# A change to a kernel

A Trainium2 kernel in raw Bass for eight cores. Each change is traced through the code before it is run; then its result is given, and at the end why.

## The inputs

From the reference program:

~~~python
D_MODEL = 1024
BATCH = 8
SEQ = 8192
DEPTH = 2
DEC_BATCH = 32
DEC_SEQ = 64
PAST_LEN = 4096
CHUNK = 64
MLP_CHUNK = 128
HEAD_DIM = 64
D_A = 512
N_HEADS_A = D_A // HEAD_DIM
D_B = 256
POOL_WINDOWS = (2, 4, 8, 16)
N_POOL_GROUPS = len(POOL_WINDOWS)
POOL_GROUP_DIM = D_B // N_POOL_GROUPS
POOL_STATE = max(POOL_WINDOWS) - 1
D_C = 256
N_HEADS_C = D_C // HEAD_DIM
CONV_W = 3
D_MIX = D_A + D_B + D_C
D_IN = 2 * D_A + D_B + 3 * D_C
D_FF = -(-8 * D_MODEL // (3 * 256)) * 256
ALPHA = (2 * DEPTH) ** 0.25
BETA = (8 * DEPTH) ** -0.25
LN_EPS = 1e-5
kernel_name = 'hybrid_stream_gmlp_pool_shortconv_step'
def setup_inputs(seed: int = 0) -> dict:
    key = jax.random.key(seed)
    ks = jax.random.split(key, 24)
    f32 = jnp.float32
    nrm = lambda k, shp, sc: jax.random.normal(k, shp, f32) * sc
    return {
        'x_prompt': nrm(ks[0], (BATCH, SEQ, D_MODEL), 1.0),
        'x_sample': nrm(ks[1], (DEC_BATCH, DEC_SEQ, D_MODEL), 1.0),
        'state_pool': nrm(ks[2], (DEPTH, DEC_BATCH, POOL_STATE, D_B), 1.0),
        'state_conv': nrm(ks[3], (DEPTH, DEC_BATCH, CONV_W - 1, D_C), 1.0),
        'ln_mix_g': 1.0 + nrm(ks[4], (DEPTH, D_MODEL), 0.02),
        'ln_mix_b': nrm(ks[5], (DEPTH, D_MODEL), 0.02),
        'w_in': nrm(ks[6], (DEPTH, D_MODEL, D_IN), D_MODEL ** -0.5),
        'v_norm_g': 1.0 + nrm(ks[7], (DEPTH, D_A), 0.02),
        'v_norm_b': nrm(ks[8], (DEPTH, D_A), 0.02),
        'w_spatial': nrm(ks[9], (DEPTH, N_HEADS_A, MLP_CHUNK, MLP_CHUNK), MLP_CHUNK ** -0.5),
        'b_spatial': 1.0 + nrm(ks[10], (DEPTH, N_HEADS_A, MLP_CHUNK), 0.02),
        'w_pool': nrm(ks[11], (DEPTH, N_POOL_GROUPS, POOL_GROUP_DIM, POOL_GROUP_DIM), POOL_GROUP_DIM ** -0.5),
        'pool_scale': 1.0 + nrm(ks[12], (DEPTH, D_B), 0.1),
        'conv_w': nrm(ks[13], (DEPTH, CONV_W, D_C), CONV_W ** -0.5),
        'w_out': nrm(ks[14], (DEPTH, D_MIX, D_MODEL), BETA * D_MIX ** -0.5),
        'ln_ffn_g': 1.0 + nrm(ks[15], (DEPTH, D_MODEL), 0.02),
        'ln_ffn_b': nrm(ks[16], (DEPTH, D_MODEL), 0.02),
        'w_gate': nrm(ks[17], (DEPTH, D_MODEL, D_FF), D_MODEL ** -0.5),
        'w_up': nrm(ks[18], (DEPTH, D_MODEL, D_FF), D_MODEL ** -0.5),
        'w_down': nrm(ks[19], (DEPTH, D_FF, D_MODEL), BETA * D_FF ** -0.5),
    }
~~~

## The kernel

This version passes the check below. Parts that the changes do not touch are left out, as marked.

~~~python
import contextlib
import numpy as np
import concourse.bass as bass
import concourse.mybir as mybir
from concourse.bass_utils import run_bass_kernel_spmd
F32 = mybir.dt.float32
F16 = mybir.dt.float16
AF = mybir.ActivationFunctionType
ALU = mybir.AluOpType
D = 1024
DFF = 2816
NFC = 22
# ... lines 13 to 16 left out
LEAD = 4
# ... lines 18 to 22 left out
    def __init__(self, sem, step=1):
        self.sem = sem
# ... lines 25 to 27 left out
    def up(self, key):
        self.n += self.step
        self.table[key] = self.n
        return self.step
# ... lines 32 to 37 left out
    def wait_ge(self, sig, key):
        v = sig.at(key)
        if self.seen.get(sig, 0) < v:
            self.seen[sig] = v
            self.eng.wait_ge(sig.sem, v)
# ... lines 43 to 47 left out
class Banks:
# ... lines 49 to 52 left out
    def take(self, gate, key, sig, sigkey, bank=None):
        b = self.n % 8 if bank is None else bank
        self.n = b + 1
        if self.gone[b] is not None:
            gate.wait_ge(*self.gone[b])
        self.gone[b] = (sig, sigkey)
        self.where[key] = b
        return b
# ... lines 61 to 68 left out
def make_blocks():
    blocks = []
    for bi in range(NB):
        subs = []
# ... lines 73 to 81 left out
def unit_tables():
    first = [("V", 0), ("V", 1)] + [("F", n) for n in ("xb", "gc", "h", "u01", "u23", "gb")] + [("O", j) for j in range(4)]
# ... lines 84 to 94 left out
def build():
# ... lines 96 to 105 left out
    ln_mix_g = din("ln_mix_g", [2, D]); ln_mix_b = din("ln_mix_b", [2, D])
# ... lines 107 to 138 left out
    wpbd = sb("wpbd", [128, 4, 128], F16)
    bmat = sb("bmat", [128, 8, 128], F32)
    idf = sb("idf", [128, 128], F32)
    idb = sb("idb", [128, 128], F16)
    cst_sb = sb("cst_sb", [128, 34], F32)
# ... lines 144 to 153 left out
    ps = nc.alloc_psum_tensor("ps", [128, 8, 512], F32)
    vng, vnb = vgb[:, 0, :], vgb[:, 1, :]
    g16, b16 = vgb[:, 0, :].bitcast(F16), vgb[:, 1, :].bitcast(F16)
# ... lines 157 to 161 left out
    xbuf = carve(0, 1056).rearrange("p (j t) -> p j t", j=2)
    pscr = carve(1056, 1056).rearrange("p (j t) -> p j t", j=2)
    zbuf = carve(2112, 1032).rearrange("p (j t) -> p j t", j=2)
    ybuf = carve(3144, 1024).rearrange("p (j t) -> p j t", j=2)
    ctmp = carve(4168, 1024).rearrange("p (j t) -> p j t", j=2)
    diff = hid[:, SC0 + 2 * 5192:SC0 + 2 * 5704].rearrange("p (j t) -> p j t", j=2)
    sttm = carve(5704, 256)
    sttm2 = carve(5960, 256)
    tl = carve(6216, 136).rearrange("p (j t) -> p j t", j=2)
# ... lines 171 to 208 left out
        si, c = (2, cc - 8) if cc >= 8 else divmod(cc, 4)
# ... lines 210 to 229 left out
    for bi in range(NB):
        for l, st in ((0, "in"), (0, "mix"), (0, "ffn"), (1, "mix")):
# ... lines 232 to 235 left out
    tiles0 = [(j, sub["si"], fh) for j in range(NJ) for sub in blocks[0] for fh in range(2)]
    with contextlib.ExitStack() as es:
# ... lines 238 to 240 left out
        pool_mm, state_mm, tail_mm, ws_mm, w_free = [sig(n) for n in ("pool_mm", "state_mm", "tail_mm", "ws_mm", "w_free")]
        ffn_cast, xb_head, xb_copy, z_head, z_copy = [sig(n) for n in ("ffn_cast", "xb_head", "xb_copy", "z_head", "z_copy")]
        conv_sc, pool_out, silu_out, sq_out, var_out, tail_copy, tail_out = [
            sig(n) for n in ("conv_sc", "pool_out", "silu_out", "sq_out", "var_out", "tail_copy", "tail_out")]
        set_act, ws_copy, vn_copy, ctail_ok, ptail_ok, c1_ok, xhat_ok = [
            sig(n) for n in ("set_act", "ws_copy", "vn_copy", "ctail_ok", "ptail_ok", "c1_ok", "xhat_ok")]
        v_stat, v_mean, v_cent, v_norm, z_mul = [sig(n) for n in ("v_stat", "v_mean", "v_cent", "v_norm", "z_mul")]
        psum_dve, diff_ok, conv_add_dve, z_bias, cat_u, cat_b, hid_ok = [
# ... lines 249 to 252 left out
        v_eps, v_rs, l_rs, l_nmr, res_g, res_mix, psum_pool, conv_add_pool = [
# ... lines 254 to 261 left out
        vnp_in, lnp_in, id_in, st_in, st2_in, cst_in, wsA_in, wsB_in, wp_in, gb16_in, stage_out = [
# ... lines 263 to 290 left out
        def unit_cast_job(m):
# ... lines 292 to 296 left out
            if k[0] == "F":
                c0 = {"xb": 1024, "gc": 1536, "h": 1792, "u01": 0, "u23": 256, "gb": 1280}[k[1]]
# ... lines 299 to 313 left out
        def seg(ap2d, nseg):
            return ap2d.rearrange("p (s q) -> p s q", s=nseg)
        class Geo:
            def __init__(self, sub):
                self.sample = sub["kind"] == "s"
                self.nch, self.c0, self.si = sub["nch"], sub["c0"], sub["si"]
                self.T, self.t0 = sub["nch"] * 128, sub["c0"] * 128
                self.nseg, self.seglen = (4, 64) if self.sample else (1, 512)
                self.var = 1 if self.sample else 0
                self.LP, self.LC = self.nseg * (15 + self.seglen), self.nseg * (2 + self.seglen)
                self.tails = self.sample or sub["last"]
                self.first = sub["first"]
            def xb_seg(self, j):
                return seg(xbuf[:, j, 0:self.LP], self.nseg)
            def z_seg(self, j):
                return seg(zbuf[:, j, 0:self.LC], self.nseg)
            def xb_valid(self, j):
                return self.xb_seg(j)[:, :, 15:]
            def z_valid(self, j, off=2):
                return self.z_seg(j)[:, :, off:off + self.seglen]
        def subkeys(bi, l, si):
            if si > 0:
                return bi, l, si - 1
            p = 2 * bi + l
            if p == 0:
                return None
            pb, pl = divmod(p - 1, 2)
            return pb, pl, len(blocks[pb]) - 1
        def gu_end(bi, l):
            return (bi, l, NJ - 1, 2, 1, 1) if bi == 0 else (bi, l, NJ - 1, "P4", 1)
        def pe_program(pe, banks):
# ... lines 345 to 349 left out
            def f_group(bi, l, G, name, j, un, freer):
                wu = unit(2 * bi + l, ("F", un)).rearrange("p (k n) -> p k n", k=8)
                key = (bi, l, G.si, name, j)
                b = banks.take(g, key, freer, key)
                jj = j % 2
                for kc in range(7):
# ... lines 356 to 361 stand in the diff
                    for l in range(2):
                        b = banks.take(g, ("ws", var, l), ws_copy, (var, l))
                        for h in range(7):
                            pe.transpose(out=psb(b)[:, h, :], in_=src_h[:, l * 8 + h, :], identity=idb[:])
                        pe.transpose(out=psb(b)[:, 7, :], in_=src_h[:, l * 8 + 7, :], identity=idb[:]).then_inc(ws_mm.sem, ws_mm.up((var, l)))
            def product(key, b, wt, mov, opens):
                for kc in range(4):
                    mm = pe.matmul(ps[:, b, :], lhsT=wt[:, kc, :], rhs=mov[:, kc, :], start=(opens and kc == 0), stop=(kc == 3),
                                   skip_group_check=True)
                mm.then_inc(g_mm.sem, g_mm.up(key))
            def first_products(bi, l, j, pair):
                wl = unit(2 * bi + l, ("L", j)).rearrange("p (w k n) -> p w k n", w=2, k=8)
                K = (bi, l, j)
                for w in range(2):
                    b = banks.take(g, ("A",) + K + (w,), hid_ok if w else silu_out, K + ("11",), bank=pair + w)
                    product(K + ("P1", w), b, wl[:, w, 0:4, :], A11, True)
            def second_products(bi, l, j):
                wl = unit(2 * bi + l, ("L", j)).rearrange("p (w k n) -> p w k n", w=2, k=8)
                K = (bi, l, j)
                for w in range(2):
                    g.wait_ge(c1_ok, K + (w,))
                    product(K + ("P2", w), banks.of(("A",) + K + (w,)), wl[:, w, 4:8, :], A12, False)
# ... lines 384 to 409 left out
            g.wait_ge(set_act, "idb")
            for bi in range(NB):
                subs = blocks[bi]
                chs = chunks_of(bi)
                for l in range(2):
                    p = 2 * bi + l
                    for sub in subs:
                        G = Geo(sub)
                        for c in range(G.nch):
                            cc = G.c0 + c
                            w0 = unit(p, ("V", 0)).rearrange("p (k n) -> p k n", k=4)
                            w1 = unit(p, ("V", 1)).rearrange("p (k n) -> p k n", k=4)
                            n = in_use(bi, l, cc)
                            g.wait_ge(xt_in[n % 4], n)
                            b = banks.take(g, ("v", bi, l, cc), v_cent, (bi, l, cc))
                            xc = xT_chunk(cc)
# ... lines 426 to 431 stand in the diff
                            f_group(bi, l, G, "gc", j, "gc", z_copy)
                        if G.sample:
                            g.wait_ge(st_in, l)
                            g.wait_ge(st2_in, l)
                            for j in range(2):
                                b = banks.take(g, ("sp", l, j), xb_head, (bi, l, G.si, j))
                                pe.matmul(ps[:, b, 0:60], lhsT=stin[0:60, 0, j * 128:(j + 1) * 128], rhs=idf[0:60, 0:60],
                                          start=True, stop=True).then_inc(state_mm.sem, state_mm.up((l, 0, j)))
                                b = banks.take(g, ("sc", l, j), z_head, (bi, l, G.si, j))
                                pe.matmul(ps[:, b, 0:8], lhsT=stin[0:8, 1, j * 128:(j + 1) * 128], rhs=idf[0:8, 0:8],
                                          start=True, stop=True).then_inc(state_mm.sem, state_mm.up((l, 1, j)))
                        for j in range(2):
# ... lines 444 to 456 stand in the diff
                            g.wait_ge(vn_copy, (bi, l, G.c0 + G.nch - 1))
                        else:
                            g.wait_ge(v_norm, (bi, l, G.c0 + G.nch - 1))
                        for j in range(4):
                            b = banks.take(g, ("z", bi, l, G.si, j), z_bias, (bi, l, G.si, j))
                            for c in range(G.nch):
                                for hh in range(2):
                                    h = 2 * j + hh
                                    sx = (l * 2 + G.var) * 8 + h
                                    mm = pe.matmul(ps[hh * 64:(hh + 1) * 64, b, c * 128:(c + 1) * 128],
                                                   lhsT=vn(G.c0 + c)[:, h * 64:(h + 1) * 64], rhs=wsT[:, sx, :], start=True, stop=True)
                                    if c == G.nch - 1 and hh == 1:
# ... lines 469 to 479 stand in the diff
                        g.wait_ge(cat_u, (bi, l, sub["si"], "u", 3))
                        g.wait_ge(cat_b, (bi, l, sub["si"], "gb", 1))
                        g.wait_ge(pool_out, (bi, l, sub["si"], 1))
                        for k in range(8):
                            wk = unit(p, ("O", k // 2)).rearrange("p (k n) -> p k n", k=2)[:, k % 2, :]
                            for hf in range(2):
                                mm = pe.matmul(ps[:, b + hf, :], lhsT=cat(k, cc * 128, (cc + 1) * 128), rhs=wk[:, hf * 512:(hf + 1) * 512],
                                               start=(k == 0), stop=(k == 7))
                            if k == 7:
# ... lines 489 to 494 stand in the diff
                                G = Geo(sub)
                                if j == 0:
                                    for c in range(G.nch):
                                        n = xb_use[bi, l, "mix", G.c0 + c]
                                        g.wait_ge(xt_in[n % 4], n)
                                for fh in range(2):
                                    for w in range(2):
                                        wr = unit(p, ("R", j, w)).rearrange("p (h k n) -> p h k n", h=2, k=8)
                                        key = (bi, l, j, G.si, fh, w)
                                        b = banks.take(g, ("g", key), hid_ok if w else silu_out, (bi, l, j, G.si, fh))
                                        for kc in range(8):
                                            mm = pe.matmul(ps[:, b, 0:G.T], lhsT=wr[:, fh, kc, :], rhs=xh(G.si)[:, kc, :],
                                                           start=(kc == 0), stop=(kc == 7))
                                        mm.then_inc(g_mm.sem, g_mm.up(key))
                    else:
# ... lines 510 to 513 left out
                        for j in range(LEAD):
                            first_products(bi, l, j, pairs[j])
                        for j in range(LEAD):
# ... lines 517 to 521 left out
                    for i, (sub, c, cc) in enumerate(chs):
                        b = banks.take_two(g, ("d", bi, l, cc), res_add, (bi, l, 1, cc))
                        for k in range(NFC):
# ... lines 525 to 535 left out
                            elif k % 2 == 1 and i == len(chs) - 1:
                                mm.then_inc(w_free.sem, w_free.up(unit_no(p, ("D", k // 2))))
        def act_program(act, banks):
# ... lines 539 to 544 left out
            def variance(bi, l, part, cc):
                N = (bi, l, part, cc)
                g.wait_ge(sq_out, N)
                act.activation(out=lvar[:, cc:cc + 1], in_=lsq[:, cc:cc + 1], func=AF.Identity, bias=epst[:, 0:1],
                               scale=1.0 / D).then_inc(var_out.sem, var_out.up(N))
# ... lines 550 to 559 left out
            def c1_copy(bi, l, j, w):
# ... lines 561 to 565 left out
                act.copy(out=c1buf(j, w), in_=ps[:, banks.of(("A",) + K + (w,)), :]).then_inc(c1_ok.sem, c1_ok.up(K + (w,)))
            def silu11(bi, l, j):
# ... lines 568 to 571 left out
                act.activation(out=s11buf[j % 2], in_=ps[:, banks.of(("A",) + K + (0,)), :], func=AF.Silu).then_inc(silu_out.sem, silu_out.up(K + ("11",)))
# ... lines 573 to 580 left out
            for bi in range(NB):
                subs = blocks[bi]
                chs = chunks_of(bi)
                n_ch = len(chs)
                for l in range(2):
                    for sub in subs:
# ... lines 587 to 614 left out
                                xb_copy.sem, xb_copy.up(S + ("xb", j)))
# ... lines 616 to 642 left out
                            act.copy(out=wpbd[:], in_=stP).then_inc(set_act.sem, set_act.up("wpbd"))
# ... lines 644 to 655 left out
                        for j in range(2):
                            act.activation(out=seg(ybuf[:, j, 0:G.T], G.nseg), in_=G.z_valid(j, 0), func=AF.Copy,
                                           scale=cw[:, l, j, 0:1]).then_inc(conv_sc.sem, conv_sc.up(S + (j, 0)))
                            for k in (1, 2):
                                if j == 1:
                                    g.wait_ge(cadd, S + (0, k))
                                act.activation(out=seg(ctmp[:, k - 1, 0:G.T], G.nseg), in_=G.z_valid(j, k), func=AF.Copy,
                                               scale=cw[:, l, j, k:k + 1]).then_inc(conv_sc.sem, conv_sc.up(S + (j, k)))
                        if G.tails:
                            for j in range(2):
                                act.copy(out=seg(tl[:, j, 0:15 * G.nseg], G.nseg), in_=G.xb_seg(j)[:, :, G.seglen:G.seglen + 15])
                                act.copy(out=seg(tl[:, j, 60:60 + 2 * G.nseg], G.nseg),
                                         in_=G.z_seg(j)[:, :, G.seglen:G.seglen + 2]).then_inc(tail_copy.sem, tail_copy.up(S + (j,)))
                            for o, m, dst in ((0, 15 * G.nseg, sttm), (60, 2 * G.nseg, sttm2)):
                                g.wait_ge(tail_mm, S + (o,))
                                act.copy(out=dst[0:m, :], in_=ps[0:m, banks.of(("tail",) + S + (o,)), 0:256]).then_inc(
                                    tail_out.sem, tail_out.up(S + (o,)))
                        for j in range(2):
                            g.wait_ge(pool_mm, S + (j,))
                            act.activation(out=cat(4 + j, G.t0, G.t0 + G.T), in_=ps[:, banks.of(("pm",) + S + (j,)), 0:G.T], func=AF.Identity,
                                           scale=pscale[:, l, j:j + 1]).then_inc(pool_out.sem, pool_out.up(S + (j,)))
# ... lines 677 to 718 left out
                    for i, (sub, c, cc) in enumerate(chs):
                        if l == 0 and i >= 1:
                            cast(bi, l, chs[i - 1][2])
                        square(bi, l, 1, cc)
                        variance(bi, l, 1, cc)
        def dve_program(dve, banks):
            g = Gate(dve)
            rw = cst_sb[:, 0:2]
            msk = cst_sb[:, 2:4]
            dve.memset(mhalf[:], -0.5)
            dve.memset(epst[:], EPS)
            dve.memset(ptail[:], 0.0)
# ... lines 731 to 737 stand in the diff
                if bi == 0 and l == 0 and G.si == 0:
                    g.wait_ge(cst_in, "all")
                if G.sample:
                    g.wait_ge(xb_head, S + (1,))
                    g.wait_ge(v_out, l)
# ... lines 743 to 784 stand in the diff
                g.wait_ge(d_mm if part else o_mm, (bi, l, cc))
                if part:
                    g.wait_ge(res_mix, (bi, l, cc))
                elif l == 0:
# ... lines 789 to 792 left out
                dve.scalar_tensor_tensor(out=xres[:, cc, :], in0=xres[:, cc, :], scalar=ALPHA, in1=ps[:, b:b + 2, :].rearrange("p a b -> p (a b)"),
                                         op0=ALU.mult, op1=ALU.add, accum_out=lsum[:, cc:cc + 1]).then_inc(res_add.sem, res_add.up(N))
                g.wait_ge(res_add, N)
                dve.tensor_scalar_mul(out=lneg[:, cc:cc + 1], in0=lsum[:, cc:cc + 1], scalar1=-1.0 / D).then_inc(res_neg.sem, res_neg.up(N))
            def mix_norm(bi, l, cc):
                n = xb_use[bi, l, "mix", cc]
                xn = xbf[:, n % 4, :]
                g.wait_ge(l_rs, (bi, l, 0, cc))
                g.wait_ge(xt_in[n % 4], n - 4)
                if cc == 0:
                    g.wait_ge(gb16_in, 2 * bi + l)
                    if bi == 0:
                        g.wait_ge(state_mm, (l, 1, 1))
                dve.tensor_scalar(out=xn, in0=xres[:, cc, :], scalar1=lneg[:, cc:cc + 1], scalar2=lrs[:, cc:cc + 1],
                                  op0=ALU.add, op1=ALU.mult).then_inc(nrm_step.sem, nrm_step.up((n, 0)))
                g.wait_ge(nrm_step, (n, 0))
                dve.tensor_tensor(out=xn, in0=xn, in1=g16, op=ALU.mult).then_inc(nrm_step.sem, nrm_step.up((n, 1)))
                g.wait_ge(nrm_step, (n, 1))
                dve.tensor_tensor(out=xn, in0=xn, in1=b16, op=ALU.add).then_inc(mix_cast.sem, mix_cast.up(n))
            def x_sums(bi, l, c):
                K = (bi, l, c)
                for q in (c, c + 4):
                    n = xb_use[bi, l, "mix", q]
                    g.wait_ge(xt_in[n % 4], n)
                cs = slice(c * 128, (c + 1) * 128)
                dve.tensor_tensor(out=S3[:, :, cs], in0=A11[:, :, cs], in1=S1[:, :, cs], op=ALU.subtract).then_inc(x_sum.sem, x_sum.up(K + (0,)))
                g.wait_ge(x_sum, K + (0,))
                dve.tensor_tensor(out=S1[:, :, cs], in0=S1[:, :, cs], in1=A22[:, :, cs], op=ALU.add).then_inc(x_sum.sem, x_sum.up(K + (1,)))
                g.wait_ge(x_sum, K + (1,))
                dve.tensor_tensor(out=S2[:, :, cs], in0=S1[:, :, cs], in1=A11[:, :, cs], op=ALU.subtract).then_inc(x_sum.sem, x_sum.up(K + (2,)))
                g.wait_ge(x_sum, K + (2,))
                dve.tensor_tensor(out=S4[:, :, cs], in0=A12[:, :, cs], in1=S2[:, :, cs], op=ALU.subtract).then_inc(x_sum.sem, x_sum.up(K + (3,)))
            def weight_sums(l, j):
# ... lines 826 to 828 left out
                for w in range(2):
# ... lines 830 to 834 left out
                    dve.tensor_tensor(out=t1, in0=b12, in1=b11, op=ALU.subtract).then_inc(t_sum.sem, t_sum.up((l, j, w, 1)))
                    dve.tensor_tensor(out=t3, in0=b22, in1=b12, op=ALU.subtract).then_inc(t_sum.sem, t_sum.up((l, j, w, 3)))
                    g.wait_ge(t_sum, (l, j, w, 1))
                    dve.tensor_tensor(out=t2, in0=b22, in1=t1, op=ALU.subtract).then_inc(t_sum.sem, t_sum.up((l, j, w, 2)))
                    g.wait_ge(t_sum, (l, j, w, 2))
                    dve.tensor_tensor(out=t4, in0=b21, in1=t2, op=ALU.subtract).then_inc(t_sum.sem, t_sum.up((l, j, w, 4)))
            def hid11(bi, l, j):
                K = (bi, l, j)
                g.wait_ge(silu_out, K + ("11",))
                g.wait_ge(g_mm, K + ("P2", 1))
                dve.tensor_tensor(out=hidv(bi, j, 0, 512), in0=s11buf[j % 2], in1=ps[:, banks.of(("A",) + K + (1,)), :], op=ALU.mult).then_inc(
                    hid_ok.sem, hid_ok.up(K + ("11",)))
            def rest(bi, l, j):
                K = (bi, l, j)
                def add_x0(w):
# ... lines 850 to 854 left out
                    dve.tensor_tensor(out=x0buf(w), in0=ps[:, banks.of(("B",) + K + (w,)), :], in1=c1buf(j, w), op=ALU.add).then_inc(x0_ok.sem, x0_ok.up(K + (w,)))
                def add_x1(w):
                    g.wait_ge(g_mm, K + ("P5", w))
                    g.wait_ge(x0_ok, K + (w,))
                    dve.tensor_tensor(out=c1buf(j, w), in0=ps[:, banks.of(("B",) + K + (w,)), :], in1=c1buf(j, w), op=ALU.add).then_inc(x1_ok.sem, x1_ok.up(K + (w,)))
                def add_22(w):
# ... lines 861 to 865 left out
                    dve.tensor_tensor(out=up_buf["22"] if w else c22g, in0=ps[:, banks.of(("D",) + K + (w,)), :], in1=c1buf(j, w), op=ALU.add).then_inc(
                        c22_ok.sem, c22_ok.up(K + (w,)))
                def add_12(w):
# ... lines 869 to 872 left out
                    dve.tensor_tensor(out=up_buf["12"] if w else c1buf(j, 0), in0=ps[:, banks.of(("C",) + K + (w,)), :], in1=c1buf(j, w), op=ALU.add).then_inc(
                        c12_ok.sem, c12_ok.up(K + (w,)))
                def add_21(w):
# ... lines 876 to 878 left out
                    dve.tensor_tensor(out=up_buf["21"] if w else x0buf(0), in0=ps[:, banks.of(("D",) + K + (w,)), :], in1=x0buf(w), op=ALU.add).then_inc(
                        c21_ok.sem, c21_ok.up(K + (w,)))
                def gated(q, okay):
# ... lines 882 to 885 left out
                    dve.tensor_tensor(out=hidv(bi, f, t0, t0 + 512), in0=silu_buf[q], in1=up_buf[q], op=ALU.mult).then_inc(
# ... lines 887 to 902 left out
            for bi in range(NB):
                subs = blocks[bi]
                chs = chunks_of(bi)
                for l in range(2):
                    for sub in subs:
# ... lines 908 to 911 left out
                        for c in range(0, G.nch, 2):
                            for q in (c, c + 1):
                                K = (bi, l, G.c0 + q)
                                g.wait_ge(v_mm, K)
                                dve.bn_stats(out=vst[:, q % 2, :], in_=ps[:, banks.of(("v",) + K), :]).then_inc(v_stat.sem, v_stat.up(K))
                                g.wait_ge(v_stat, K)
                                dve.bn_aggr(out=vmv[:, G.c0 + q, :], in_=vst[:, q % 2, :]).then_inc(v_mean.sem, v_mean.up(K))
                            for q in (c, c + 1):
                                K = (bi, l, G.c0 + q)
# ... lines 921 to 927 left out
                                dve.scalar_tensor_tensor(out=sscr[:, q % 2, :], in0=ps[:, banks.of(("v",) + K), :], scalar=vmv[:, G.c0 + q, 0:1],
                                                         in1=vng, op0=ALU.subtract, op1=ALU.mult).then_inc(v_cent.sem, v_cent.up(K))
                            for q in (c, c + 1):
                                cc = G.c0 + q
                                K = (bi, l, cc)
                                g.wait_ge(v_cent, K)
                                g.wait_ge(v_rs, (bi, l, G.c0 + c + 1))
                                if G.si == 0 and c == 0 and not (bi == 0 and l == 0):
                                    pb, pl = divmod(2 * bi + l - 1, 2)
                                    g.wait_ge(d_mm, (pb, pl, chunks_of(pb)[-1][2]))
                                dst = vout[:, q, :] if G.sample else vn(cc)
                                dve.scalar_tensor_tensor(out=dst, in0=sscr[:, q % 2, :], scalar=vrs[:, cc:cc + 1], in1=vnb,
# ... lines 940 to 945 stand in the diff
                            g.wait_ge(z_copy, S + ("gc", j))
                            dve.tensor_tensor(out=G.z_valid(j), in0=G.z_valid(j), in1=seg(ps[:, banks.of(zk), 0:G.T], G.nseg),
                                              op=ALU.mult).then_inc(z_mul.sem, z_mul.up(zk))
                        if bi == 0 and l == 0 and G.si == 0:
# ... lines 950 to 965 stand in the diff
                            wb = G.seglen if G.sample else 128
                            g.wait_ge(z_mm, S + (j,))
                            if j >= 2:
                                g.wait_ge(cat_u, S + ("u", j - 2))
                            else:
                                g.wait_ge(v_norm, (bi, l, G.c0 + G.nch - 1))
                            dve.tensor_tensor(out=sscr[:, j % 2, 0:G.T].rearrange("p (c i) -> p c i", c=nb),
                                              in0=ps[:, banks.of(("z",) + S + (j,)), 0:G.T].rearrange("p (c i) -> p c i", c=nb),
                                              in1=bmat[:, bx:bx + 1, 0:wb].broadcast_to([128, nb, wb]), op=ALU.add).then_inc(z_bias.sem, z_bias.up(S + (j,)))
                            uk = S + ("u", j)
                            g.wait_ge(z_bias, S + (j,))
# ... lines 977 to 982 stand in the diff
                            g.wait_ge(conv_add_dve if bi == 0 else conv_add_pool, S + (j, 2))
                            dve.tensor_tensor(out=cat(6 + j, G.t0, G.t0 + G.T), in0=ybuf[:, j, 0:G.T], in1=ps[:, banks.of(bk), 0:G.T],
                                              op=ALU.mult).then_inc(cat_b.sem, cat_b.up(bk))
                    for i, (sub, c, cc) in enumerate(chs):
                        residual(bi, l, 0, cc)
                        if i >= 1:
                            mix_norm(bi, l, chs[i - 1][2])
                        if bi > 0 and i == 7:
                            x_sums(bi, l, 0)
                    if bi == 0:
                        mix_norm(bi, l, chs[-1][2])
                        g.wait_ge(tails_out, (bi, l, 2, 1))
                        for i, (j, si, fh) in enumerate(tiles0):
                            G = Geo(subs[si])
                            if si == 0 and fh == 0:
                                weight_sums(l, j)
                            key = (bi, l, j, si, fh)
                            g.wait_ge(silu_out, key)
                            g.wait_ge(g_mm, key + (1,))
# ... lines 1002 to 1015 stand in the diff
                        for j in range(NJ):
                            rest(bi, l, j)
                    for i, (sub, c, cc) in enumerate(chs):
# ... lines 1019 to 1024 left out
                        dve.scalar_tensor_tensor(out=xres[:, cc, :], in0=xres[:, cc, :], scalar=lneg[:, cc:cc + 1], in1=lng[:],
                                                 op0=ALU.add, op1=ALU.mult).then_inc(res_cent.sem, res_cent.up(N))
                        g.wait_ge(res_cent, N)
                        g.wait_ge(l_rs, N)
                        dve.scalar_tensor_tensor(out=xres[:, cc, :], in0=xres[:, cc, :], scalar=lrs[:, cc:cc + 1], in1=lnbt[:],
                                                 op0=ALU.mult, op1=ALU.add).then_inc(res_done.sem, res_done.up(N))
        def pool_program(pool, banks):
# ... lines 1032 to 1058 left out
            def mix_rows(bi, l, cc):
                K = (bi, l, cc)
                g.wait_ge(xhat_ok, K)
                pool.tensor_tensor(out=xres[:, cc, :], in0=xres[:, cc, :], in1=lng[:], op=ALU.mult).then_inc(res_g.sem, res_g.up(K))
                g.wait_ge(res_g, K)
                pool.tensor_tensor(out=xres[:, cc, :], in0=xres[:, cc, :], in1=lnbt[:], op=ALU.add).then_inc(res_mix.sem, res_mix.up(K))
# ... lines 1065 to 1071 left out
            g.wait_ge(set_dve, "tails")
            for bi in range(NB):
                subs = blocks[bi]
                chs = chunks_of(bi)
                n_ch = len(chs)
                for l in range(2):
                    p = 2 * bi + l
# ... lines 1079 to 1084 stand in the diff
                        endsub = sub is subs[-1]
                        before = subkeys(bi, l, G.si)
                        for c in range(0, G.nch, 2):
                            cc = G.c0 + c + 1
# ... lines 1089 to 1094 left out
                            pool.tensor_scalar(out=vrs[:, cc - 1:cc + 1], in0=vmv[:, cc - 1:cc + 1, 1], scalar1=1.0, scalar2=EPS,
                                               op0=ALU.mult, op1=ALU.add).then_inc(v_eps.sem, v_eps.up(K))
                            root(v_rs, K, vrs[:, cc - 1:cc + 1], vrs[:, cc - 1:cc + 1], v_eps, 2)
                        if G.sample:
# ... lines 1099 to 1109 stand in the diff
                            g.wait_ge(set_act, "wpbd")
                            for q in range(5, n_ch):
                                load_rows(0, q)
                        if bi > 0:
                            LP = G.LP
                            A, B = pscr[:, 0, :], pscr[:, 1, :]
                            g.wait_ge(xb_head, S)
                            g.wait_ge(xb_copy, S + ("xb", 0))
                            if before is not None:
                                g.wait_ge(diff_ok, before + (1,))
                            X = xbuf[:, 0, :]
                            pool.tensor_tensor(out=A[:, 1:LP], in0=X[:, 1:LP], in1=X[:, 0:LP - 1], op=ALU.add).then_inc(
                                psum_pool.sem, psum_pool.up(S + (0, 2)))
                            X = xbuf[:, 1, :]
                            g.wait_ge(xb_copy, S + ("xb", 1))
                            g.wait_ge(diff_ok, S + (0,))
                            pool.tensor_tensor(out=A[:, 1:LP], in0=X[:, 1:LP], in1=X[:, 0:LP - 1], op=ALU.add).then_inc(
                                psum_pool.sem, psum_pool.up(S + (1, 2)))
                            g.wait_ge(psum_pool, S + (1, 2))
                            pool.tensor_tensor(out=B[:, 3:LP], in0=A[:, 3:LP], in1=A[:, 1:LP - 2], op=ALU.add).then_inc(
                                psum_pool.sem, psum_pool.up(S + (1, 4)))
# ... lines 1131 to 1136 stand in the diff
                                    if k == 2:
                                        g.wait_ge(conv_add_pool, S + (j, 1))
                                    yv = ybuf[:, j, 0:G.T]
                                    pool.tensor_tensor(out=yv, in0=yv, in1=ctmp[:, k - 1, 0:G.T], op=ALU.add).then_inc(
                                        conv_add_pool.sem, conv_add_pool.up(S + (j, k)))
                        if endsub:
                            for k in (("F", "u01"), ("F", "u23"), ("F", "gb")):
                                freed(k)
                    for i, (sub, c, cc) in enumerate(chs):
# ... lines 1146 to 1150 left out
                        pool.tensor_tensor(out=lnmr[:, cc:cc + 1], in0=lneg[:, cc:cc + 1], in1=lrs[:, cc:cc + 1], op=ALU.mult).then_inc(
                            l_nmr.sem, l_nmr.up((bi, l, cc)))
                    g.wait_ge(lnp_in, (bi, l, 0))
                    if bi == 0:
                        for j in range(NJ):
                            if j >= 1 and j <= n_ch:
                                mix_rows(bi, l, chs[j - 1][2])
# ... lines 1158 to 1180 left out
        def sp_program(sp, banks):
            g = Gate(sp)
            lnsrc = {0: (ln_mix_g, ln_mix_b), 1: (ln_ffn_g, ln_ffn_b)}
            def load_vn(p):
# ... lines 1185 to 1191 left out
                sp.dma_start(out=vng, in_=v_norm_g[l:l + 1, :].broadcast_to([128, 512])).then_inc(vnp_in.sem, vnp_in.up((p, 0)))
                sp.dma_start(out=vnb, in_=v_norm_b[l:l + 1, :].broadcast_to([128, 512])).then_inc(vnp_in.sem, vnp_in.up(p))
            def load_ln(bi, l, part):
# ... lines 1195 to 1200 left out
                sp.dma_start(out=lng[:], in_=gs[l:l + 1, :].broadcast_to([128, D])).then_inc(lnp_in.sem, lnp_in.up((bi, l, part, 0)))
                sp.dma_start(out=lnbt[:], in_=bs[l:l + 1, :].broadcast_to([128, D])).then_inc(lnp_in.sem, lnp_in.up((bi, l, part)))
# ... lines 1203 to 1218 left out
                sp.dma_start(out=wst[l, pos_s["A", j]], in_=stage[:, 0:2048]).then_inc(stage_out.sem, stage_out.up((l, j, 0)))
                sp.dma_start(out=wst[l, pos_s["B", j]][:, 0:1024], in_=stage[:, 2048:3072]).then_inc(stage_out.sem, stage_out.up((l, j, 1)))
# ... lines 1221 to 1261 left out
            sp.dma_start(out=stA, in_=w_spatial.rearrange("l h i j -> i (l h) j")).then_inc(wsA_in.sem, wsA_in.up("A"))
# ... lines 1263 to 1282 left out
            for bi in range(NB):
                subs = blocks[bi]
                chs = chunks_of(bi)
# ... lines 1286 to 1361 left out
        banks = Banks()
# ... lines 1363 to 1389 left out
    up = (p >= 64)
# ... lines 1391 to 1425 left out
    return tuple(np.ascontiguousarray(a.astype(np.float32)) for a in (y_p, y_s, pp, pss, cp, cs, vs))
# ... lines 1427 to 1431 left out
~~~

## The check

Each version is built for the chip and then run in the instruction-level simulator with its race detector on. The run must end, and the outputs must be finite and agree with the reference within bounds. A version can fail by a data race, a semaphore race, a deadlock, NaN or inf, wrong values, a read of memory that it has not written, or a refusal by the build. The simulator fills memory that was never written with NaN and refuses most reads of bytes that still belong to an earlier tile.

## Change 1, to the kernel above

~~~diff
--- before.py
+++ after.py
@@ -356,6 +356,20 @@
                     pe.matmul(ps[:, b, 0:G.T], lhsT=wu[:, kc, jj * 128:(jj + 1) * 128], rhs=xh(G.si)[:, kc, :], start=(kc == 0), stop=False)
                 pe.matmul(ps[:, b, 0:G.T], lhsT=wu[:, 7, jj * 128:(jj + 1) * 128], rhs=xh(G.si)[:, 7, :],
                           start=False, stop=True).then_inc(f_mm.sem, f_mm.up(key))
+            def pooled(bi, l, G):
+                if G.tails:
+                    g.wait_ge(tail_copy, (bi, l, G.si, 1))
+                    for o, m in ((0, 15 * G.nseg), (60, 2 * G.nseg)):
+                        b = banks.take(g, ("tail", bi, l, G.si, o), tail_out, (bi, l, G.si, o))
+                        pe.matmul(ps[0:m, b, 0:128], lhsT=tl[:, 0, o:o + m], rhs=idf[:, :], start=True, stop=True)
+                        pe.matmul(ps[0:m, b, 128:256], lhsT=tl[:, 1, o:o + m], rhs=idf[:, :],
+                                  start=True, stop=True).then_inc(tail_mm.sem, tail_mm.up((bi, l, G.si, o)))
+                g.wait_ge(set_act, "wpbd")
+                for j in range(2):
+                    b = banks.take(g, ("pm", bi, l, G.si, j), pool_out, (bi, l, G.si, j))
+                    g.wait_ge(diff_ok, (bi, l, G.si, j))
+                    pe.matmul(ps[:, b, 0:G.T], lhsT=wpbd[:, l * 2 + j, :], rhs=diff[:, j, 0:G.T],
+                              start=True, stop=True).then_inc(pool_mm.sem, pool_mm.up((bi, l, G.si, j)))
             def spatial_setup():
                 g.wait_ge(set_act, "cats")
                 for var, src_h in ((0, catA), (1, catB)):
@@ -426,6 +440,8 @@
                             for kc in range(7):
                                 pe.matmul(ps[:, b, :], lhsT=xc[:, kc, :], rhs=(w0 if kc < 4 else w1)[:, kc % 4, :], start=(kc == 0), stop=False)
                             pe.matmul(ps[:, b, :], lhsT=xc[:, 7, :], rhs=w1[:, 3, :], start=False, stop=True).then_inc(v_mm.sem, v_mm.up((bi, l, cc)))
+                        if G.si > 0:
+                            pooled(bi, l, Geo(subs[G.si - 1]))
                         for j in range(2):
                             f_group(bi, l, G, "xb", j, "xb", xb_copy)
                         for j in range(2):
@@ -444,13 +460,6 @@
                             f_group(bi, l, G, "h", j, "h", z_mul)
                         if bi == 0 and l == 0 and G.si == 0:
                             spatial_setup()
-                        if G.tails:
-                            g.wait_ge(tail_copy, (bi, l, G.si, 1))
-                            for o, m in ((0, 15 * G.nseg), (60, 2 * G.nseg)):
-                                b = banks.take(g, ("tail", bi, l, G.si, o), tail_out, (bi, l, G.si, o))
-                                pe.matmul(ps[0:m, b, 0:128], lhsT=tl[:, 0, o:o + m], rhs=idf[:, :], start=True, stop=True)
-                                pe.matmul(ps[0:m, b, 128:256], lhsT=tl[:, 1, o:o + m], rhs=idf[:, :],
-                                          start=True, stop=True).then_inc(tail_mm.sem, tail_mm.up((bi, l, G.si, o)))
                         if bi == 0 and l == 0 and G.si == 0:
                             g.wait_ge(set_dve, "mask")
                         if G.sample:
@@ -469,11 +478,6 @@
                                         mm.then_inc(z_mm.sem, z_mm.up((bi, l, G.si, j)))
                             f_group(bi, l, G, "u", j, "u01" if j < 2 else "u23", cat_u)
                         for j in range(2):
-                            b = banks.take(g, ("pm", bi, l, G.si, j), pool_out, (bi, l, G.si, j))
-                            g.wait_ge(diff_ok, (bi, l, G.si, j))
-                            pe.matmul(ps[:, b, 0:G.T], lhsT=wpbd[:, l * 2 + j, :], rhs=diff[:, j, 0:G.T],
-                                      start=True, stop=True).then_inc(pool_mm.sem, pool_mm.up((bi, l, G.si, j)))
-                        for j in range(2):
                             f_group(bi, l, G, "gb", j, "gb", cat_b)
                     for i, (sub, c, cc) in enumerate(chs):
                         b = banks.take_two(g, ("o", bi, l, cc), res_add, (bi, l, 0, cc))
@@ -489,6 +493,8 @@
                                 mm.then_inc(o_mm.sem, o_mm.up((bi, l, cc)))
                             elif k % 2 == 1 and i == len(chs) - 1:
                                 mm.then_inc(w_free.sem, w_free.up(unit_no(p, ("O", k // 2))))
+                        if i == 0:
+                            pooled(bi, l, Geo(subs[-1]))
                     if bi == 0:
                         for j in range(NJ):
                             for sub in subs:
@@ -731,7 +737,7 @@
             dve.memset(ctail[:], 0.0).then_inc(set_dve.sem, set_dve.up("tails"))
             dve.memset(stB, 0.0)
             dve.memset(stP, 0.0).then_inc(set_dve.sem, set_dve.up("zeros"))
-            def pool_sums(bi, l, G):
+            def pool_sums(bi, l, G, j):
                 S = (bi, l, G.si)
                 LP = G.LP
                 A, B = pscr[:, 0, :], pscr[:, 1, :]
@@ -743,42 +749,41 @@
                     g.wait_ge(vn_copy, (bi, l, G.c0 + G.nch - 1))
                 else:
                     g.wait_ge(xb_head, S)
-                for j in range(2):
-                    X = xbuf[:, j, :]
-                    g.wait_ge(xb_copy, S + ("xb", j))
-                    if bi == 0:
-                        dve.tensor_tensor(out=A[:, 1:LP], in0=X[:, 1:LP], in1=X[:, 0:LP - 1], op=ALU.add).then_inc(psum_dve.sem, psum_dve.up(S + (j, 2)))
-                        g.wait_ge(psum_dve, S + (j, 2))
-                        if j == 1:
-                            dve.tensor_tensor(out=B[:, 3:LP], in0=A[:, 3:LP], in1=A[:, 1:LP - 2], op=ALU.add).then_inc(
-                                psum_dve.sem, psum_dve.up(S + (j, 4)))
-                            g.wait_ge(psum_dve, S + (j, 4))
-                            dve.tensor_tensor(out=A[:, 7:LP], in0=B[:, 7:LP], in1=B[:, 3:LP - 4], op=ALU.add).then_inc(
-                                psum_dve.sem, psum_dve.up(S + (j, 8)))
-                            g.wait_ge(psum_dve, S + (j, 8))
-                    else:
-                        g.wait_ge(psum_pool, S + (j, 8 if j else 2))
-                    if j == 0:
-                        dve.scalar_tensor_tensor(out=B[:, 3:LP], in0=A[:, 1:LP - 2], scalar=msk[:, 0:1], in1=A[:, 3:LP],
-                                                 op0=ALU.mult, op1=ALU.add).then_inc(psum_dve.sem, psum_dve.up(S + (j, "w")))
-                    else:
-                        dve.scalar_tensor_tensor(out=B[:, 15:LP], in0=A[:, 7:LP - 8], scalar=msk[:, 1:2], in1=A[:, 15:LP],
-                                                 op0=ALU.mult, op1=ALU.add).then_inc(psum_dve.sem, psum_dve.up(S + (j, "w")))
-                    g.wait_ge(psum_dve, S + (j, "w"))
-                    if subkeys(bi, l, G.si) is not None:
-                        g.wait_ge(pool_mm, subkeys(bi, l, G.si) + (j,))
-                    Bv = seg(B[:, 0:LP], G.nseg)[:, :, 15:]
-                    st = dve.scalar_tensor_tensor(out=seg(diff[:, j, 0:G.T], G.nseg), in0=Bv, scalar=rw[:, j:j + 1], in1=G.xb_valid(j),
-                                                  op0=ALU.mult, op1=ALU.subtract)
-                    if G.first:
-                        st.then_inc(psum_dve.sem, psum_dve.up(S + (j, "d")))
-                        rc = cst_sb[:, 4 + 15 * j:4 + 15 * (j + 1)]
-                        dve.tensor_tensor(out=A[:, 0:15], in0=B[:, 15:30], in1=rc, op=ALU.mult).then_inc(psum_dve.sem, psum_dve.up(S + (j, "f")))
-                        g.wait_ge(psum_dve, S + (j, "f"))
-                        st = dve.tensor_tensor(out=diff[:, j, 0:15], in0=A[:, 0:15], in1=X[:, 15:30], op=ALU.subtract)
-                    st.then_inc(diff_ok.sem, diff_ok.up(S + (j,)))
-                    if bi == 0:
-                        g.wait_ge(diff_ok, S + (j,))
+                X = xbuf[:, j, :]
+                g.wait_ge(xb_copy, S + ("xb", j))
+                if bi == 0:
+                    dve.tensor_tensor(out=A[:, 1:LP], in0=X[:, 1:LP], in1=X[:, 0:LP - 1], op=ALU.add).then_inc(psum_dve.sem, psum_dve.up(S + (j, 2)))
+                    g.wait_ge(psum_dve, S + (j, 2))
+                    if j == 1:
+                        dve.tensor_tensor(out=B[:, 3:LP], in0=A[:, 3:LP], in1=A[:, 1:LP - 2], op=ALU.add).then_inc(
+                            psum_dve.sem, psum_dve.up(S + (j, 4)))
+                        g.wait_ge(psum_dve, S + (j, 4))
+                        dve.tensor_tensor(out=A[:, 7:LP], in0=B[:, 7:LP], in1=B[:, 3:LP - 4], op=ALU.add).then_inc(
+                            psum_dve.sem, psum_dve.up(S + (j, 8)))
+                        g.wait_ge(psum_dve, S + (j, 8))
+                else:
+                    g.wait_ge(psum_pool, S + (j, 8 if j else 2))
+                if j == 0:
+                    dve.scalar_tensor_tensor(out=B[:, 3:LP], in0=A[:, 1:LP - 2], scalar=msk[:, 0:1], in1=A[:, 3:LP],
+                                             op0=ALU.mult, op1=ALU.add).then_inc(psum_dve.sem, psum_dve.up(S + (j, "w")))
+                else:
+                    dve.scalar_tensor_tensor(out=B[:, 15:LP], in0=A[:, 7:LP - 8], scalar=msk[:, 1:2], in1=A[:, 15:LP],
+                                             op0=ALU.mult, op1=ALU.add).then_inc(psum_dve.sem, psum_dve.up(S + (j, "w")))
+                g.wait_ge(psum_dve, S + (j, "w"))
+                if subkeys(bi, l, G.si) is not None:
+                    g.wait_ge(pool_mm, subkeys(bi, l, G.si) + (j,))
+                Bv = seg(B[:, 0:LP], G.nseg)[:, :, 15:]
+                st = dve.scalar_tensor_tensor(out=seg(diff[:, j, 0:G.T], G.nseg), in0=Bv, scalar=rw[:, j:j + 1], in1=G.xb_valid(j),
+                                              op0=ALU.mult, op1=ALU.subtract)
+                if G.first:
+                    st.then_inc(psum_dve.sem, psum_dve.up(S + (j, "d")))
+                    rc = cst_sb[:, 4 + 15 * j:4 + 15 * (j + 1)]
+                    dve.tensor_tensor(out=A[:, 0:15], in0=B[:, 15:30], in1=rc, op=ALU.mult).then_inc(psum_dve.sem, psum_dve.up(S + (j, "f")))
+                    g.wait_ge(psum_dve, S + (j, "f"))
+                    st = dve.tensor_tensor(out=diff[:, j, 0:15], in0=A[:, 0:15], in1=X[:, 15:30], op=ALU.subtract)
+                st.then_inc(diff_ok.sem, diff_ok.up(S + (j,)))
+                if bi == 0:
+                    g.wait_ge(diff_ok, S + (j,))
             def residual(bi, l, part, cc):
                 N = (bi, l, part, cc)
                 b = banks.of(("d" if part else "o", bi, l, cc))
@@ -940,6 +945,7 @@
                                                          op0=ALU.mult, op1=ALU.add).then_inc(v_norm.sem, v_norm.up(K))
                         if G.sample:
                             g.wait_ge(v_norm, (bi, l, G.c0 + G.nch - 1))
+                        pool_sums(bi, l, G, 0)
                         for j in range(2):
                             zk = S + ("h", j)
                             g.wait_ge(f_mm, zk)
@@ -950,16 +956,7 @@
                             for sl in range(2):
                                 g.wait_ge(ws_copy, (0, sl))
                                 dve.memset(wsT[64:128, sl * 16:sl * 16 + 8, 0:64], 0.0).then_inc(set_dve.sem, set_dve.up("mask" if sl else "mask0"))
-                        pool_sums(bi, l, G)
-                        if bi == 0:
-                            for j in range(2):
-                                for k in (1, 2):
-                                    g.wait_ge(conv_sc, S + (j, k))
-                                    yv = seg(ybuf[:, j, 0:G.T], G.nseg)
-                                    if k == 2:
-                                        g.wait_ge(conv_add_dve, S + (j, 1))
-                                    dve.tensor_tensor(out=yv, in0=yv, in1=seg(ctmp[:, k - 1, 0:G.T], G.nseg), op=ALU.add).then_inc(
-                                        conv_add_dve.sem, conv_add_dve.up(S + (j, k)))
+                        pool_sums(bi, l, G, 1)
                         for j in range(4):
                             bx = l * 4 + j
                             nb = G.T // G.seglen if G.sample else G.nch
@@ -977,6 +974,15 @@
                             g.wait_ge(f_mm, uk)
                             dve.tensor_tensor(out=cat(j, G.t0, G.t0 + G.T), in0=sscr[:, j % 2, 0:G.T], in1=ps[:, banks.of(uk), 0:G.T],
                                               op=ALU.mult).then_inc(cat_u.sem, cat_u.up(uk))
+                        if bi == 0:
+                            for j in range(2):
+                                for k in (1, 2):
+                                    g.wait_ge(conv_sc, S + (j, k))
+                                    yv = seg(ybuf[:, j, 0:G.T], G.nseg)
+                                    if k == 2:
+                                        g.wait_ge(conv_add_dve, S + (j, 1))
+                                    dve.tensor_tensor(out=yv, in0=yv, in1=seg(ctmp[:, k - 1, 0:G.T], G.nseg), op=ALU.add).then_inc(
+                                        conv_add_dve.sem, conv_add_dve.up(S + (j, k)))
                         for j in range(2):
                             bk = S + ("gb", j)
                             g.wait_ge(f_mm, bk)
@@ -1002,14 +1008,13 @@
                             dve.tensor_tensor(out=hidv(bi, j + NJ * fh, G.t0, G.t0 + G.T), in0=sscr[:, i % 2, 0:G.T],
                                               in1=ps[:, banks.of(("g", key + (1,))), 0:G.T], op=ALU.mult).then_inc(hid_ok.sem, hid_ok.up(key))
                     else:
+                        x_sums(bi, l, 1)
+                        mix_norm(bi, l, 7)
+                        x_sums(bi, l, 2)
                         hid11(bi, l, 0)
-                        mix_norm(bi, l, 7)
-                        x_sums(bi, l, 1)
-                        hid11(bi, l, 1)
-                        x_sums(bi, l, 2)
                         x_sums(bi, l, 3)
-                        hid11(bi, l, 2)
-                        hid11(bi, l, 3)
+                        for j in range(1, LEAD):
+                            hid11(bi, l, j)
                         g.wait_ge(mix_cast, xb_use[bi, l, "mix", 7])
                         if subs[-1]["last"]:
                             g.wait_ge(tails_out, (bi, l, 1, 1))
@@ -1079,6 +1084,10 @@
                     def freed(k):
                         if bi == 0:
                             cast_unit(unit_no(p, k) + NSLOT)
+                    def load_gb16():
+                        g.wait_ge(v_norm, (bi, l, chs[-1][2]))
+                        pool.dma_start(out=g16, in_=ln_mix_g[l:l + 1, :].broadcast_to([128, D])).then_inc(gb16_in.sem, gb16_in.up((p, 0)))
+                        pool.dma_start(out=b16, in_=ln_mix_b[l:l + 1, :].broadcast_to([128, D])).then_inc(gb16_in.sem, gb16_in.up(p))
                     for sub in subs:
                         G = Geo(sub)
                         S = (bi, l, G.si)
@@ -1099,11 +1108,10 @@
                             g.wait_ge(v_norm, (bi, l, G.c0 + G.nch - 1))
                             pool.dma_start(out=o_v[l].rearrange("(c p) d -> p c d", p=128), in_=vout).then_inc(v_out.sem, v_out.up(l))
                         if endsub:
-                            g.wait_ge(v_norm, (bi, l, G.c0 + G.nch - 1))
-                            pool.dma_start(out=g16, in_=ln_mix_g[l:l + 1, :].broadcast_to([128, D])).then_inc(gb16_in.sem, gb16_in.up((p, 0)))
-                            pool.dma_start(out=b16, in_=ln_mix_b[l:l + 1, :].broadcast_to([128, D])).then_inc(gb16_in.sem, gb16_in.up(p))
                             for k in (("V", 0), ("V", 1), ("F", "xb"), ("F", "gc"), ("F", "h")):
                                 freed(k)
+                            if bi == 0:
+                                load_gb16()
                         if bi == 0 and l == 0 and G.si == 0:
                             for q in range(5):
                                 load_rows(0, q)
@@ -1131,6 +1139,8 @@
                             g.wait_ge(psum_pool, S + (1, 4))
                             pool.tensor_tensor(out=A[:, 7:LP], in0=B[:, 7:LP], in1=B[:, 3:LP - 4], op=ALU.add).then_inc(
                                 psum_pool.sem, psum_pool.up(S + (1, 8)))
+                            if endsub:
+                                load_gb16()
                             for j in range(2):
                                 for k in (1, 2):
                                     g.wait_ge(conv_sc, S + (j, k))
~~~

### Trace

**Step 1. Hunks in order.**
1. PE: new `pooled(bi, l, G)`, holding the tail matmuls (`tl`, `idf`, two banks) and pool matmuls (`diff`, `wpbd`, two banks), plus a wait on `set_act` "wpbd".
2. PE: after the v matmuls of sub G, `pooled` runs for sub G.si-1.
3. PE: the tail block leaves its place before z.
4. PE: the pool matmuls leave their place before gb.
5. PE: after output chunk i == 0, `pooled(subs[-1])`.
6. DVE: `pool_sums` takes j; the loop goes.
7. DVE: `pool_sums(…, 0)` before `z_mul`.
8. DVE: `pool_sums(…, 1)` after it; block-0 conv adds leave.
9. DVE: those adds return after the z/u loop.
10. DVE, bi > 0: `x_sums`, `mix_norm(7)`, `hid11` reordered.
11. Pool: `load_gb16` defined; in block 0 after the `freed` calls, else after the pool sums.

**Step 2. Is every sub pooled exactly once, before its output chunks?** `divmod(cc, 4)` and `cc >= 8` give block 0 subs 0, 1, 2 with 4, 4, 2 chunks; the `i == 7` lines agree with two subs of 4 elsewhere. In block 0, `pooled(0)` runs in sub 1, `pooled(1)` in sub 2, `pooled(2)` after output chunk 0. In later blocks, `pooled(0)` runs in sub 1 and `pooled(1)` after chunk 0. Chunk 0 waits `pool_out` of `sub["si"]` = 0 only, whose pool matmuls are already issued. The last sub's output starts at i = 8 or i = 4. A block of one sub would hang here, but none is that short.

**Step 3. ACT still waits `pool_mm` at the end of its sub; can the v matmuls of G+1 need ACT beyond that?** Bank takes at the end of a prompt sub are z0 u0 z1 u1 z2 u2 z3 u3 gb0 gb1, then v0..v3, pm0, pm1, xb0, xb1. Eight back, v0 has z1's bank, v1 u1, v2 z2, v3 u2, pm0 z3, pm1 u3, xb0 gb0. All are released on DVE by `z_bias`, `cat_u` or `cat_b`. `cat_b` needs `conv_sc`, which ACT issues before its tails and pool waits. Later z0 takes pm0's bank and waits `pool_out(G-1, 0)`, done by ACT before it enters G. No cycle in the banks. The v matmuls also wait `xt_in`; where ACT casts a layer's last chunk for l = 1 is in left-out lines, so that place stays unseen.

**Step 4. `diff` has one buffer.** Writer: `pool_sums(G, j)` after `g.wait_ge(pool_mm, subkeys(bi, l, G.si) + (j,))`. `pooled(G-1)` now comes after v(G), but before xb(G), while DVE reaches `pool_sums(G, 0)` after v(G)'s norms. For `diff`, PE needs only `diff_ok(G-1)`, which DVE made earlier. For si = 0 the predecessor is the previous layer's last sub, pooled after its chunk 0. The order holds both ways.

**Step 5. `diff` and `tl` lie in `hid`; can a feed-forward write beat the later reads?** In block 0 the write to `hidv` waits `g_mm`, in later blocks `hid11` waits `g_mm` "P2". Those matmuls follow all output chunks on PE. The Trainium skill's TensorE page states that matmuls start and complete in program order, so `g_mm` also covers the pooled reads. ACT's `tail_out` writes go to `sttm` and `sttm2`, and DVE's `tails_out` waits stand where they stood. The consumer of `sttm` is left out.

**Step 6. The tails.** Sample sub: `tail_copy` comes from ACT after its conv scales; ACT then waits `tail_mm`. PE meets this after output chunk 0, which depends on sub 0's cats and on nothing ACT does after `tail_copy`. Before that PE passes gb, whose banks are z's. gb's `cat_b` needs `conv_sc`, before the tails. It closes.

**Step 7. Conv adds moved behind z/u in block 0.** ACT stops at j = 1, k = 1 on `cadd(0, 1)`. DVE reaches the add after the u products, which need `z_mm`, `f_mm` and no ACT work of this sub from its conv scales on. The old PE `tail_copy` wait before z would have made a cycle with this; it was removed. DVE then does (0,1), (0,2), (1,1), (1,2), as ACT issues them, and `cat_b` still waits `(j, 2)`.

**Step 8. `pool_sums(0)` before `z_mul`.** It waits `xb_copy(0)` and, for a sample, `xb_head`, `v_out`, `vn_copy`. The state matmuls precede h on PE; `v_out` follows `v_norm` on Pool. A cycle arises if ACT did `vn_copy` after its `z_mul` wait. Lines 656 to 676 hold no `vn_copy`; its exact place is left out. For bi > 0, Pool's `(0, 2)` needs `xb_copy` and `diff_ok(before)`; its j = 1 work needs `diff_ok(S, 0)`, which DVE now makes earlier. For bi = 0 the closing `g.wait_ge(diff_ok, S + (j,))` guards A and B between the two calls. The pscr write at si = 0 follows the `d_mm` wait before `v_norm`.

**Step 9. `load_gb16`.** `vgb` is read last by `v_norm` of `chs[-1]`, and the helper waits exactly that. Both DMAs keep their keys and the wait for `p` is for the full count of both. In block 0 the casts before it wait for PE's use of V and F units, none of which needs `gb16`; `mix_norm` asks later.

**Step 10. DVE reorder for bi > 0.** `x_sums(1)` reads chunks 1 and 5; `mix_norm(5)` ran at i = 6. `x_sums(2)` needs 6, normalized at i = 7; `x_sums(3)` needs 7, after `mix_norm(7)`. `residual(7)` waited `o_mm` of chunk 7, so output reads are finished before any of these sums, as with `x_sums(0)`. "P1" and "P2" take A11 and A12, tokens 0 to 511, and wait on no sum, so `hid11(0)` can follow. `hid11` keeps order 0 to 3, so `hid_ok` counts agree.

**Step 11. `wpbd` and operands.** ACT's `act.copy(out=wpbd…)` comes before its conv in sub 0, and `pooled` waits for it. Matmul shapes and dtypes are unchanged; each tail's two matmuls write disjoint columns and accumulate nothing.

**Step 12. Weighing.** No printed line gives a cycle or an unordered pair. The riskiest new access is the late read of `diff` and `tl` after output chunk 0, closed for `diff` by the `pool_mm` wait and for `hid` by `g_mm` behind it on PE. What remains is unseen placement on ACT and SP, which would show as a hang. The forecast is a pass.

Verdict before the run: it passes the check (chance of passing: 77 in 100).

### Result

The version passed the check. It also gave the right result on a Trainium2 chip.

## Why change 1 passed

A near version failed with a data race:

~~~text
RaceCondition: Single-core race (core 0)
READ(wpbd) without proper synchronization with prior op WRITE(wpbd) which is Activation instruction #15, but this READ is only synchronized with Activation instructions through #14.
Prior Instruction I-29025 : ACT TensorCopy out=[dt.float16@wpbd_set:[[512, 128], [1, 512]]] in=[dt.float32@xres_set+5120:[[10240, 128], [1, 512]]]  update:S[set_act]++1
Current Instruction I-312 :  PE Matmult out=[dt.float32@ps_set+2048:[[4096, 128], [1, 512]]] in=[dt.float16@hid_set+25744:[[28160, 128], [1, 512]], dt.float16@wpbd_set:[[512, 128], [1, 128]]] start_tensor_calc=True stop_tensor_calc=True tile_size=(128, 128) tile_position=(0, 0)  update:S[pool_mm]++1
~~~

From that version to this one:

~~~diff
--- before.py
+++ after.py
@@ -365,4 +365,5 @@
                         pe.matmul(ps[0:m, b, 128:256], lhsT=tl[:, 1, o:o + m], rhs=idf[:, :],
                                   start=True, stop=True).then_inc(tail_mm.sem, tail_mm.up((bi, l, G.si, o)))
+                g.wait_ge(set_act, "wpbd")
                 for j in range(2):
                     b = banks.take(g, ("pm", bi, l, G.si, j), pool_out, (bi, l, G.si, j))
~~~

The pool matmuls could most easily have lost their order against ACT's one-time `act.copy(out=wpbd[:], in_=stP)`. In the kernel before this change no printed PE wait named it; the printed `g.wait_ge(set_act, "wpbd")` stands on Pool. Likely protection: `pm` takes followed `u3`, so in the first sub pm0 reused z0's bank and waited `z_bias`. DVE issued that only after the conv adds' `g.wait_ge(conv_sc, S + (j, k))`, and ACT's conv scaling is printed after the `wpbd` copy.

This change moves those adds behind the z/u loop. The matmuls move behind the next sub's v. Counting takes from v0 in bank 0, pm0 falls in bank 4, last held by z3, and pm1 in bank 5, last held by u3. Their releases, `z_bias` and `cat_u`, and `diff_ok` now all precede DVE's `conv_sc` wait, so they no longer carry the copy.

The near version's message shows exactly this. I-312 writes `ps_set+2048`, which is 2048 / 512 = bank 4, signals `pool_mm` and reads `wpbd` at offset 0. It is ordered only through ACT instruction #14, while I-29025, the copy that updates `set_act`, is #15. The sole differing line, `g.wait_ge(set_act, "wpbd")`, orders that pair directly. The rule, that a read needs synchronization with the prior write, comes from the message.

The trace in hindsight. Step 11 decided it in one line, "`pooled` waits for it", without seeing that the moved conv adds had removed the indirect order. Step 12 instead named the late read of `diff` and `tl` as riskiest, so the central risk was closed but not recognised.

Step 6 is false in "gb, whose banks are z's": eight takes back, gb0 has z0's bank and gb1 has u0's. Its conclusion stands, since both are released on DVE before `cat_b`.

Step 3's list of takes fails where the next sub is the sample, which has two v chunks: there pm0 and pm1 take z2's and u2's banks, and the take for `("sp", l, 1)`, not z0, gets pm0's bank. Its conclusion stands, since z2 and u2 are released on DVE and that take waits the same `pool_out(G-1, 0)`.

Step 8 gives the `xb_head` wait to the sample alone, while the `else` branch `g.wait_ge(xb_head, S)` makes a prompt sub wait for it too; the pass shows that this closes no cycle.

Steps 3 and 8 left ACT's cast and `vn_copy` places unseen, and steps 5 and 12 left `sttm`'s consumer and SP unseen; the pass settles that none of them hangs or races here.

To carry over. When a consumer or the waits ahead of it move on raw Bass engines, check that its one-time setup data still has an order: a bank release may have carried it indirectly through another engine's later wait.
